# Moving the per-token norm factor of the feed-forward up branch from the hidden activations to the down-projection output

A Trainium2 kernel in raw Bass, reviewed for correctness before it was run.

## The reference

~~~python
import math
import jax, jax.numpy as jnp
from jax import lax
import numpy as np
D_MODEL = 1024
BATCH = 1
SEQ = 512
DEPTH = 1
DEC_BATCH = 8
DEC_SEQ = 8
PAST_LEN = 4096
PAGE_SIZE = 128
EPS = 1e-6
D_FF = ((8 * D_MODEL // 3 + 127) // 128) * 128
GLA_WIDTH = D_MODEL // 2
GLA_HEADS = 4
GLA_DV = GLA_WIDTH // GLA_HEADS
GLA_DK = GLA_DV // 2
GLA_QK_WIDTH = GLA_HEADS * GLA_DK
GLA_GATE_RANK = 16
GLA_TAU = 16.0
GLA_CHUNK = 16
S5_WIDTH = D_MODEL - GLA_WIDTH
S5_P = 16
S5_GROUPS = S5_WIDTH // S5_P
S5_N = 64
S5_DT_MIN = 0.001
S5_DT_MAX = 0.1
MIX_WIDTH = GLA_WIDTH + S5_WIDTH
CROSS_HEADS = 4
CROSS_DH = D_MODEL // CROSS_HEADS
MEM_LEN = 256
IN_SIZES = (GLA_QK_WIDTH, GLA_QK_WIDTH, GLA_WIDTH, GLA_GATE_RANK, GLA_WIDTH, S5_WIDTH)
IN_WIDTH = sum(IN_SIZES)
SPLIT_POINTS = tuple(int(s) for s in np.cumsum(IN_SIZES)[:-1])
kernel_name = "hymba_gla_s5_macaron_decode_step"
def rms_norm(x, g):
    xf = x.astype(jnp.float32)
    y = xf * lax.rsqrt(jnp.mean(xf * xf, axis=-1, keepdims=True) + EPS)
    return (y * g.astype(jnp.float32)).astype(x.dtype)
def swiglu(x, w_gu, w_down):
    g, u = jnp.split(x @ w_gu, 2, axis=-1)
    return (jax.nn.silu(g) * u) @ w_down
def gla_recurrence(q, k, v, log_a, s0):
    bsz, t, h, _ = q.shape
    dv = v.shape[-1]
    n_chunks = -(-t // GLA_CHUNK)
    pad = n_chunks * GLA_CHUNK - t
    def to_chunks(a):
        a = jnp.pad(a, ((0, 0), (0, pad), (0, 0), (0, 0)))
        return a.reshape(bsz, n_chunks, GLA_CHUNK, h, a.shape[-1]).transpose(1, 0, 3, 2, 4)
    qc, kc, vc, lc = to_chunks(q), to_chunks(k), to_chunks(v), to_chunks(log_a)
    bc = jnp.cumsum(lc, axis=3)
    causal = jnp.tril(jnp.ones((GLA_CHUNK, GLA_CHUNK), dtype=bool))[:, :, None]
    def step(s, inp):
        qi, ki, vi, bi = inp
        o_inter = jnp.einsum('bhtd,bhde->bhte', qi * jnp.exp(bi), s)
        rel = bi[:, :, :, None, :] - bi[:, :, None, :, :]
        decay = jnp.exp(jnp.where(causal, rel, -jnp.inf))
        scores = jnp.einsum('bhtd,bhsd,bhtsd->bhts', qi, ki, decay)
        o_intra = jnp.einsum('bhts,bhse->bhte', scores, vi)
        b_last = bi[:, :, -1:, :]
        s_new = jnp.exp(b_last[:, :, 0, :])[..., None] * s + jnp.einsum(
            'bhsd,bhse->bhde', ki * jnp.exp(b_last - bi), vi)
        return s_new, o_inter + o_intra
    s_final, o = lax.scan(step, s0, (qc, kc, vc, bc))
    o = o.transpose(1, 0, 3, 2, 4).reshape(bsz, n_chunks * GLA_CHUNK, h, dv)[:, :t]
    return o, s_final
def s5_discretise(lambda_re, lambda_im, log_dt, b_re, b_im):
    lr = lambda_re.astype(jnp.float32)
    li = lambda_im.astype(jnp.float32)
    dt = jnp.exp(log_dt.astype(jnp.float32))[:, None]
    mag = jnp.exp(dt * lr)
    ab_re = mag * jnp.cos(dt * li)
    ab_im = mag * jnp.sin(dt * li)
    den = lr * lr + li * li
    coef_re = ((ab_re - 1.0) * lr + ab_im * li) / den
    coef_im = (ab_im * lr - (ab_re - 1.0) * li) / den
    br = b_re.astype(jnp.float32)
    bi = b_im.astype(jnp.float32)
    bb_re = coef_re[..., None] * br - coef_im[..., None] * bi
    bb_im = coef_re[..., None] * bi + coef_im[..., None] * br
    return ab_re, ab_im, bb_re, bb_im
def complex_affine_combine(e1, e2):
    a1r, a1i, b1r, b1i = e1
    a2r, a2i, b2r, b2i = e2
    return (a2r * a1r - a2i * a1i,
            a2r * a1i + a2i * a1r,
            a2r * b1r - a2i * b1i + b2r,
            a2r * b1i + a2i * b1r + b2i)
def s5_mixer(u, x0_re, x0_im, lambda_re, lambda_im, log_dt, b_re, b_im, c_re, c_im, d_skip, w_glu, b_glu):
    ab_re, ab_im, bb_re, bb_im = s5_discretise(lambda_re, lambda_im, log_dt, b_re, b_im)
    bu_re = jnp.einsum('btgp,gnp->btgn', u, bb_re)
    bu_im = jnp.einsum('btgp,gnp->btgn', u, bb_im)
    first_re = bu_re[:, :1] + (ab_re * x0_re - ab_im * x0_im)[:, None]
    first_im = bu_im[:, :1] + (ab_re * x0_im + ab_im * x0_re)[:, None]
    bu_re = jnp.concatenate([first_re, bu_re[:, 1:]], axis=1)
    bu_im = jnp.concatenate([first_im, bu_im[:, 1:]], axis=1)
    a_re = jnp.broadcast_to(ab_re, bu_re.shape)
    a_im = jnp.broadcast_to(ab_im, bu_im.shape)
    _, _, xr, xi = lax.associative_scan(complex_affine_combine, (a_re, a_im, bu_re, bu_im), axis=1)
    y = (jnp.einsum('btgn,gpn->btgp', xr, c_re.astype(jnp.float32))
         - jnp.einsum('btgn,gpn->btgp', xi, c_im.astype(jnp.float32))
         + d_skip.astype(jnp.float32) * u)
    z = jax.nn.gelu(y)
    out = z * jax.nn.sigmoid(jnp.einsum('btgp,gpq->btgq', z, w_glu.astype(jnp.float32))
                             + b_glu.astype(jnp.float32))
    return out, xr[:, -1], xi[:, -1]
def memory_kv(mem, g_mem, w_ckv):
    bsz = mem.shape[0]
    k, v = jnp.split(rms_norm(mem, g_mem) @ w_ckv, 2, axis=-1)
    return (k.reshape(bsz, MEM_LEN, CROSS_HEADS, CROSS_DH),
            v.reshape(bsz, MEM_LEN, CROSS_HEADS, CROSS_DH))
def cross_attend(xn, mem_k, mem_v, w_cq, w_co):
    bsz, t, _ = xn.shape
    q = (xn @ w_cq).reshape(bsz, t, CROSS_HEADS, CROSS_DH)
    s = jnp.einsum('bthd,bmhd->bhtm', q, mem_k).astype(jnp.float32) * (CROSS_DH ** -0.5)
    p = jax.nn.softmax(s, axis=-1).astype(mem_v.dtype)
    o = jnp.einsum('bhtm,bmhd->bthd', p, mem_v).reshape(bsz, t, D_MODEL)
    return o @ w_co
def trunk_layer(x, s_gla0, s5_re0, s5_im0, mem_k, mem_v, w):
    bsz, t, _ = x.shape
    f32 = jnp.float32
    h = x + 0.5 * swiglu(rms_norm(x, w['g_ffn1']), w['w_ffn1_gu'], w['w_ffn1_down'])
    u = rms_norm(h, w['g_mix'])
    q, k, v, zg, r, us5 = jnp.split(u @ w['w_in'], SPLIT_POINTS, axis=-1)
    q = q.reshape(bsz, t, GLA_HEADS, GLA_DK).astype(f32) * (GLA_DK ** -0.5)
    k = k.reshape(bsz, t, GLA_HEADS, GLA_DK).astype(f32)
    v = v.reshape(bsz, t, GLA_HEADS, GLA_DV).astype(f32)
    log_a = jax.nn.log_sigmoid(zg.astype(f32) @ w['w_gla_gate'].astype(f32)
                               + w['b_gla_gate'].astype(f32)) / GLA_TAU
    log_a = log_a.reshape(bsz, t, GLA_HEADS, GLA_DK)
    o, s_gla = gla_recurrence(q, k, v, log_a, s_gla0.astype(f32))
    o = rms_norm(o, w['g_gla_out']) * jax.nn.silu(r.reshape(bsz, t, GLA_HEADS, GLA_DV).astype(f32))
    o_s5, s5_re, s5_im = s5_mixer(
        us5.reshape(bsz, t, S5_GROUPS, S5_P).astype(f32), s5_re0.astype(f32), s5_im0.astype(f32),
        w['s5_lambda_re'], w['s5_lambda_im'], w['s5_log_dt'], w['s5_b_re'], w['s5_b_im'],
        w['s5_c_re'], w['s5_c_im'], w['s5_d'], w['s5_w_glu'], w['s5_b_glu'])
    mix = jnp.concatenate([o.reshape(bsz, t, GLA_WIDTH), o_s5.reshape(bsz, t, S5_WIDTH)], axis=-1)
    h = h + mix.astype(x.dtype) @ w['w_out']
    h = h + cross_attend(rms_norm(h, w['g_cross']), mem_k, mem_v, w['w_cq'], w['w_co'])
    h = h + 0.5 * swiglu(rms_norm(h, w['g_ffn2']), w['w_ffn2_gu'], w['w_ffn2_down'])
    return h, s_gla, s5_re, s5_im
def setup_inputs(seed: int = 0) -> dict:
    key = jax.random.key(seed)
    ks = iter(jax.random.split(key, 48))
    f32 = jnp.float32
    def nrm(shape, scale):
        return jax.random.normal(next(ks), shape, f32) * scale
    def gain(shape):
        return jnp.ones(shape, f32) + nrm(shape, 0.02)
    L = DEPTH
    inp = {}
    inp['x_prompt'] = nrm((BATCH, SEQ, D_MODEL), 1.0)
    inp['x_sample'] = nrm((DEC_BATCH, DEC_SEQ, D_MODEL), 1.0)
    inp['state_gla'] = nrm((L, DEC_BATCH, GLA_HEADS, GLA_DK, GLA_DV), 1.0)
    inp['state_s5_re'] = nrm((L, DEC_BATCH, S5_GROUPS, S5_N), 0.1)
    inp['state_s5_im'] = nrm((L, DEC_BATCH, S5_GROUPS, S5_N), 0.1)
    inp['cache_mem_k'] = nrm((L, DEC_BATCH, MEM_LEN, CROSS_HEADS, CROSS_DH), 1.0)
    inp['cache_mem_v'] = nrm((L, DEC_BATCH, MEM_LEN, CROSS_HEADS, CROSS_DH), 1.0)
    inp['mem_prompt'] = nrm((BATCH, MEM_LEN, D_MODEL), 1.0)
    inp['g_ffn1'] = gain((L, D_MODEL))
    inp['w_ffn1_gu'] = nrm((L, D_MODEL, 2 * D_FF), D_MODEL ** -0.5)
    inp['w_ffn1_down'] = nrm((L, D_FF, D_MODEL), D_FF ** -0.5)
    inp['g_mix'] = gain((L, D_MODEL))
    inp['w_in'] = nrm((L, D_MODEL, IN_WIDTH), D_MODEL ** -0.5)
    inp['w_gla_gate'] = nrm((L, GLA_GATE_RANK, GLA_QK_WIDTH), GLA_GATE_RANK ** -0.5)
    inp['b_gla_gate'] = nrm((L, GLA_QK_WIDTH), 0.1)
    inp['g_gla_out'] = gain((L, GLA_DV))
    inp['s5_lambda_re'] = -0.5 + nrm((L, S5_GROUPS, S5_N), 0.01)
    inp['s5_lambda_im'] = (math.pi * jnp.broadcast_to(jnp.arange(S5_N, dtype=f32), (L, S5_GROUPS, S5_N))
                           + nrm((L, S5_GROUPS, S5_N), 0.01))
    inp['s5_log_dt'] = jax.random.uniform(next(ks), (L, S5_GROUPS), f32,
                                          math.log(S5_DT_MIN), math.log(S5_DT_MAX))
    inp['s5_b_re'] = nrm((L, S5_GROUPS, S5_N, S5_P), (2.0 * S5_P) ** -0.5)
    inp['s5_b_im'] = nrm((L, S5_GROUPS, S5_N, S5_P), (2.0 * S5_P) ** -0.5)
    inp['s5_c_re'] = nrm((L, S5_GROUPS, S5_P, S5_N), (2.0 * S5_N) ** -0.5)
    inp['s5_c_im'] = nrm((L, S5_GROUPS, S5_P, S5_N), (2.0 * S5_N) ** -0.5)
    inp['s5_d'] = nrm((L, S5_GROUPS, S5_P), 1.0)
    inp['s5_w_glu'] = nrm((L, S5_GROUPS, S5_P, S5_P), S5_P ** -0.5)
    inp['s5_b_glu'] = nrm((L, S5_GROUPS, S5_P), 0.1)
    inp['w_out'] = nrm((L, MIX_WIDTH, D_MODEL), MIX_WIDTH ** -0.5)
    inp['g_cross'] = gain((L, D_MODEL))
    inp['g_mem'] = gain((L, D_MODEL))
    inp['w_cq'] = nrm((L, D_MODEL, D_MODEL), D_MODEL ** -0.5)
    inp['w_ckv'] = nrm((L, D_MODEL, 2 * D_MODEL), D_MODEL ** -0.5)
    inp['w_co'] = nrm((L, D_MODEL, D_MODEL), D_MODEL ** -0.5)
    inp['g_ffn2'] = gain((L, D_MODEL))
    inp['w_ffn2_gu'] = nrm((L, D_MODEL, 2 * D_FF), D_MODEL ** -0.5)
    inp['w_ffn2_down'] = nrm((L, D_FF, D_MODEL), D_FF ** -0.5)
    inp['g_final'] = gain((D_MODEL,))
    return inp
def reference(x_prompt, x_sample, state_gla, state_s5_re, state_s5_im, cache_mem_k, cache_mem_v,
              mem_prompt, g_ffn1, w_ffn1_gu, w_ffn1_down, g_mix, w_in, w_gla_gate, b_gla_gate,
              g_gla_out, s5_lambda_re, s5_lambda_im, s5_log_dt, s5_b_re, s5_b_im, s5_c_re, s5_c_im,
              s5_d, s5_w_glu, s5_b_glu, w_out, g_cross, g_mem, w_cq, w_ckv, w_co, g_ffn2,
              w_ffn2_gu, w_ffn2_down, g_final):
    bp = x_prompt.shape[0]
    f32 = jnp.float32
    hp, hs = x_prompt, x_sample
    gla_p, re_p, im_p, mk_p, mv_p = [], [], [], [], []
    gla_s, re_s, im_s = [], [], []
    for l in range(DEPTH):
        w = {
            'g_ffn1': g_ffn1[l], 'w_ffn1_gu': w_ffn1_gu[l], 'w_ffn1_down': w_ffn1_down[l],
            'g_mix': g_mix[l], 'w_in': w_in[l], 'w_gla_gate': w_gla_gate[l], 'b_gla_gate': b_gla_gate[l],
            'g_gla_out': g_gla_out[l], 's5_lambda_re': s5_lambda_re[l], 's5_lambda_im': s5_lambda_im[l],
            's5_log_dt': s5_log_dt[l], 's5_b_re': s5_b_re[l], 's5_b_im': s5_b_im[l],
            's5_c_re': s5_c_re[l], 's5_c_im': s5_c_im[l], 's5_d': s5_d[l], 's5_w_glu': s5_w_glu[l],
            's5_b_glu': s5_b_glu[l], 'w_out': w_out[l], 'g_cross': g_cross[l], 'w_cq': w_cq[l],
            'w_co': w_co[l], 'g_ffn2': g_ffn2[l], 'w_ffn2_gu': w_ffn2_gu[l], 'w_ffn2_down': w_ffn2_down[l],
        }
        mk, mv = memory_kv(mem_prompt, g_mem[l], w_ckv[l])
        hp, sg, sr, si = trunk_layer(
            hp,
            jnp.zeros((bp, GLA_HEADS, GLA_DK, GLA_DV), f32),
            jnp.zeros((bp, S5_GROUPS, S5_N), f32),
            jnp.zeros((bp, S5_GROUPS, S5_N), f32),
            mk, mv, w)
        gla_p.append(sg); re_p.append(sr); im_p.append(si); mk_p.append(mk); mv_p.append(mv)
        hs, sg, sr, si = trunk_layer(hs, state_gla[l], state_s5_re[l], state_s5_im[l],
                                     cache_mem_k[l], cache_mem_v[l], w)
        gla_s.append(sg); re_s.append(sr); im_s.append(si)
    y_prompt = rms_norm(hp, g_final)
    y_sample = rms_norm(hs, g_final)
    return (y_prompt, y_sample,
            jnp.stack(gla_p), jnp.stack(re_p), jnp.stack(im_p), jnp.stack(mk_p), jnp.stack(mv_p),
            jnp.stack(gla_s), jnp.stack(re_s), jnp.stack(im_s))
_drawn_inputs = setup_inputs
def setup_inputs(seed=0):
    import zlib
    import numpy as np
    out = dict(_drawn_inputs(seed))
    spreads = {}
    factors = {'g_ffn1': 5.317,
     'g_gla_out': 36.258,
     's5_lambda_re': 63.246,
     's5_c_re': 28.823,
     's5_c_im': 27.763,
     's5_b_glu': 89.583,
     'g_cross': 31.514,
     'g_mem': 7.47,
     'g_ffn2': 7.599,
     'g_final': 25.48,
     's5_w_glu': 3.209}
    for name, (base, spread) in spreads.items():
        noise = np.random.default_rng([zlib.crc32(name.encode()), seed]).standard_normal(out[name].shape)
        drawn = base * np.exp(spread * noise) if base else spread * noise
        out[name] = __import__('jax').numpy.asarray(drawn.astype(out[name].dtype))
    for name, factor in factors.items():
        out[name] = (out[name] * factor).astype(out[name].dtype)
    return out
~~~

## The kernel before

This version passed the check below.

Parts that the change does not touch are left out, as marked.

~~~python
import math
from contextlib import ExitStack
import concourse.bass as bass
from concourse import mybir
F32 = mybir.dt.float32
F32R = mybir.dt.float32r
I32 = mybir.dt.int32
ALU = mybir.AluOpType
ACT = mybir.ActivationFunctionType
AX = mybir.AxisListType.X
P = 128
D = 1024
KD = D // P
TP, NB, BT = 512, 8, 8
TS = NB * BT
T = TP + TS
TH = T // 2
NT = (T + P - 1) // P
F = 2816
FT = F // P
FGROUPS = (8, 8, 6)
EPS = 1e-6
H, DK, DV, RANK = 4, 64, 128, 16
TAU = 16.0
CH = 64
LEVELS = (1, 2, 4, 8, 16, 32)
NCH = TP // CH
# ... lines 28 to 31 left out
M = 256
CD = 256
TWO_PI = 6.283185307179586
PI_A, PI_B = 6.28125, 0.0019350051879882812
PI_C = TWO_PI - PI_A - PI_B
LN2_HI, LN2_LO = 0.693359375, -2.12194440054690581e-4
ROUND = 12582912.0
MW = 10752
C_ID, C_SCAN, C_MASK, C_CHUNK, C_BATCH = 0, P, P + T, P + T + 7 * CH, P + T + 7 * CH + C5P
C_END = C_BATCH + NB
G_FFN1, G_MIX, G_CROSS, G_FFN2, G_FINAL, G_MEM = range(6)
def hymba_kernel(nc, A, O, consts):
    with ExitStack() as ctx:
        def sb(name, shape, dt=F32):
            return ctx.enter_context(nc.sbuf_tensor(name, shape, dt))
        def alias(name, floats, dt=F32):
            with nc.sbuf_tensor(name, [P, floats], dt) as t:
                return t
        sems = {}
        def S(name):
            if name not in sems:
                sems[name] = ctx.enter_context(nc.semaphore(name))
# ... lines 54 to 75 left out
        R = sb("R", [P, T])
        gua = sb("gua", [P, 3, T])
        gs, us, act = (gua[:, i, :] for i in range(3))
        mst = sb("mst", [P, 24])
        ARr = alias("ARr", 16 * T + MW, F32R)
        AR = sb("AR", [P, 16 * T + MW])
        PR = AR[:, 0:16 * T].rearrange("p (f t) -> p f t", t=T)
        MM = AR[:, 16 * T:16 * T + MW]
# ... lines 84 to 93 left out
        PS = ctx.enter_context(nc.psum_tensor("PS", [P, 8, 512], F32))
# ... lines 95 to 105 left out
        QP = view(Hs, 0, 2, T)
        KS = PR[:, 6:8, :]
        TOT = {1: zb, 2: gs.rearrange("p (f n) -> p f n", f=2), 4: view(MM, 10384, 2, T // 4), 8: view(MM, 8896, 2, T // 8),
# ... lines 109 to 113 left out
        GATE_ROWS = (0, 32, 64, 112)
# ... lines 115 to 122 left out
        QM = view(MM, 9168, 2, NB, TS)
# ... lines 124 to 128 left out
        CA = view(MM, 0, G, L5 + 1, P5)
# ... lines 130 to 136 left out
        TT = view(Hs, 4096, G, P)
# ... lines 138 to 144 left out
        WT = view(AR, 5120, G, L5, P5)
# ... lines 146 to 153 left out
        UT = AR[0:C5, 8 * T:8 * T + 4096].rearrange("p (g s q) -> p g s q", g=G, s=L5)
# ... lines 155 to 158 left out
        XS = view(AR, 12 * T, G, C5)
        keep5 = view(AR, 12 * T, G, C5P)
        wglu = view(Hs, 8704, 4, P)
        zT = view(Hs, 4608, 4, T)
        sig, sog = (view(MM, 1280, T), us), (gs, act)
        s1o = view(MM, 8448, 3, P)
        Snew = view(AR, 4 * T, 2, NB, DV)
        KVT = view(MM, 0, 16, M)
        KVN = view(MM, 4096, 2, 2 * D)
# ... lines 168 to 173 left out
        PT = view(AR, 8 * T, H, 2, TP)
        KB = [view(Hs, 2048 * i, 2, D) for i in range(4)]
        KB += [view(Xs, 4096, 2, D), view(Xs, 6144, 2, D), KB[0], KB[1]]
        VB = [KB[2], KB[3], KB[4], KB[5], view(MM, 0, 2, D), view(MM, 2048, 2, D), view(AR, 2048, 2, D), KB[4]]
        KBT = [[view(Hs, 8192, 2, M), view(Hs, 8704, 2, M), view(AR, 8704, 2, M), view(MM, 10240, 2, M)],
# ... lines 179 to 186 left out
        ROWS = dict(prompt=(1, 2, 4, 5), decode=(3, 6))
        EXPS = dict(prompt=(4, 8, 13, 17), decode=(9, 18))
        TURNS = dict(prompt=(1, 2, 3, 5), decode=(4, 6))
        HK, PLAIN = KD // 2, {(1, 0): 4, (2, 0): 2, (1, 2): FGROUPS[2]}
# ... lines 191 to 205 left out
        YB = (4, 6, 0, 2, 4)
# ... lines 207 to 220 left out
        def ffn(which):
            f0 = 0
            for i, nf in enumerate(FGROUPS):
                add("gu", A[f"w_ffn{which}_gu"], 2 * nf, KD, 0, (f0 * P, F + f0 * P, P), f0=f0 + (which - 1) * FT,
                    seven=2 * PLAIN.get((which, i), 0))
                add("down", A[f"w_ffn{which}_down"], KD, nf, f0 * P, (0, P, 2 * P),
                    norm=(1 if which == 1 else 4) if i == 2 else None, half=True)
                f0 += nf
        ffn(1)
        add("proj", A["w_in"], 8, KD, 0, [D + RANK + (4 + i) * P for i in range(4)] + [i * P for i in range(4)])
        add("proj", A["w_in"], 8, KD, 0, [(4 + i) * P for i in range(4)] + [D + RANK + i * P for i in range(4)])
        add("kv", A["w_ckv"], 16, KD, 0, (0, P, 2 * P))
        add("down", A["w_out"], KD, KD, 0, (0, P, 2 * P), norm=2, half=False)
        add("q", A["w_cq"], KD, KD, 0, (0, P, 2 * P))
        add("down", A["w_co"], KD, KD, 0, (0, P, 2 * P), norm=3, half=False)
        ffn(2)
        W_IN, KV, W_OUT, W_Q, W_O, FFN2 = 6, 8, 9, 10, 11, 12
# ... lines 238 to 241 left out
        FIRST_UNIT = [0]
# ... lines 243 to 255 left out
        def before(v):
            return blocks[units[v]][0]["f0"] + tile_of(v)
        gain_of = {0: G_FFN1, 1: G_MIX, 2: G_CROSS, 3: G_FFN2, 4: G_FINAL}
        s_load, s_const = S("s_load"), S("s_const")
# ... lines 260 to 270 left out
        ss, rt, r_ready = S("ss"), S("rt"), S("r_ready")
        g_scaled, g_act, hid, hid_hi, hid_lo = (S(n) for n in (
            "g_scaled", "g_act", "hid", "hid_hi", "hid_lo"))
        gla_out, s5_out, kv_out = S("gla_out"), S("s5_out"), S("kv_out")
        y_out = S("y_out")
        POINT = {name: i + 1 for names in (
# ... lines 277 to 411 left out
        def _(e):
# ... lines 413 to 429 left out
            TTT, TSC = e.tensor_tensor, e.tensor_scalar
# ... lines 431 to 491 left out
            def s5_parameters():
# ... lines 493 to 521 left out
                own(TTT(BV, BV, tb, ALU.subtract))
                e.sem_inc(S("pool_points"), 1)
            def s5_tables():
                dt, dr, th, mag, r8, sn, cs, lr, li, t0, t1, t2, fr, fi = (sm[:, i, :] for i in range(14))
# ... lines 526 to 551 left out
                own(TSC(sg[64:128], sg[64:128], -1.0, None, ALU.mult))
                e.sem_inc(S("pool_points"), 1)
            def plain_lows(i):
                for v in range(FIRST_UNIT[i], FIRST_UNIT[i + 1]):
# ... lines 556 to 605 left out
        def _(e):
# ... lines 607 to 740 left out
            def seven_group(i, within=None, each=None):
# ... lines 742 to 744 left out
                for b in range(KD):
                    if b == 0:
                        e.wait_ge(S("c_ok"), 2 * v + 1)
                    elif b == 1:
                        e.wait_ge(S("e_ok"), 4 * v + 4)
                    dense(groups[gi]["n0"] + b, b % 2, groups[gi]["K"], yh, yl, ready=(hid_lo, groups[gi - 1]["f0"]) if b == 0 else None,
                          each=each if b == KD - 1 else None)
                    if within and b == 3:
# ... lines 753 to 765 left out
            dense_group(4, xh, xl)
            dense_group(5, yh, yl, ready=(hid_lo, groups[4]["f0"]))
            s5_matrices()
            def gate_rank(k0):
# ... lines 770 to 907 left out
            TURN_K = (6, 7, 1, 3, 6)
# ... lines 909 to 1043 left out
            MIXED = (4, 5, 6, 7, 0, 2, 1, 3)
# ... lines 1045 to 1235 left out
        def _(e):
            mark = Mark(e)
            def conv(n):
                if n >= len(blocks) or n in sevens:
                    return
                K = blocks[n][0]["K"]
# ... lines 1242 to 1308 left out
            def unit(v):
# ... lines 1310 to 1322 left out
                e.wait_ge(g_scaled, before(v) + 1)
                e.wait_ge(hid, before(v))
                e.activation(act[:], gs[:], ACT.Silu).then_inc(g_act, 1)
            def hidden_high(v):
                e.wait_ge(hid, before(v) + 1)
                e.activation(yh[:, tile_of(v), :], us[:], ACT.Copy).then_inc(hid_hi, 1)
            def hidden(i, n, par, g):
                if par == 0:
                    e.wait_ge(g_scaled, i + (g["f0"] + 1))
                    e.activation(act[:], gs[:], ACT.Silu).then_inc(g_act, 1)
                else:
                    e.wait_ge(hid, i + (g["f0"] + 1))
                    e.activation(chunk(yh, i), us[:], ACT.Copy).then_inc(hid_hi, 1)
            def second_half_high():
                e.wait_ge(S("kept_ok"), 2)
# ... lines 1338 to 1434 left out
            def cross(r):
# ... lines 1436 to 1440 left out
                for a in (0, 64):
                    e.activation(dw[64 - a:128 - a], d[a:a + 64, :, 0:C5P], ACT.Copy).then_inc(S("dw_ok"), 1)
            def swap(half):
                gg = slice(16 * half, 16 * half + 16)
                e.wait_ge(S("dve_points"), POINT["scan_ok"])
                e.activation(zin[0:64, gg, :], zz[64:128, gg, :], ACT.Copy).then_inc(S("swap_a"), 1)
# ... lines 1447 to 1641 left out
            values_high(7)
            e.wait_ge(kv_out, 64)
            n0 = groups[W_O]["n0"]
            for k in range(KD):
                conv(n0 + k + 2)
                if k:
                    tokens_high(k - 1, base=4 * HK)
                e.wait_ge(ps_free, seq(n0 + k) + 3)
                norm_in(3, k // 2, k % 2)
                if k < HK:
                    gained(k, G_FFN2)
            n0 = groups[FFN2]["n0"]
            for b in range(4):
                i = b // 2
                if b == 0:
                    rms(3)
                    tokens_high(KD - 1, base=4 * HK)
                conv(n0 + b + 2)
                if b == 2:
                    high_gate(FIRST_FFN2)
                elif b == 3:
                    high_sums(FIRST_FFN2)
                hidden(i, n0 + b, b % 2, groups[FFN2])
            e.wait_ge(S("t_lo"), 2 * HK)
            e.wait_ge(acc_ready, 24)
            for i in range(2, 5):
                seven_group(i)
            e.wait_ge(ss, 5)
            e.activation(yst[:, 0, :], bank(1, NT), ACT.Sqrt, bias=eps[:]).then_inc(rt, 1)
            e.wait_ge(S("yst_ok"), 1)
            for j, at in ((1, 2), (3, 3)):
                e.wait_ge(S("y_tr"), at)
                e.activation(yo[:, j, :], bank(YB[j], D), ACT.Copy, scale=yst[:, 0, j:j + 1]).then_inc(S("yo_a"), 1)
            e.wait_ge(S("y_tr"), 5)
            e.activation(yo[0:TS, 4, D // 2:D], bank(YB[4] + 1, D // 2, rows=TS), ACT.Copy, scale=yst[0:TS, 0, 4:5]).then_inc(S("yo_a"), 1)
            e.wait_ge(S("yo_a"), 2)
            e.dma_start(O["y_p"][0, 3 * P:4 * P, :], yo[:, 3, :]).then_inc(y_out, 16)
            e.wait_ge(S("yo_a"), 3)
            e.wait_ge(S("yo_d"), 3)
            e.dma_start(O["y_s"].rearrange("b t d -> (b t) d"), yo[0:TS, 4, :]).then_inc(y_out, 16)
            e.wait_ge(s5_out, 16 * 6)
            e.wait_ge(gla_out, 64)
        @block.vector
        def _(e):
            mark = Mark(e)
            TTT, TSC, STT, CP = e.tensor_tensor, e.tensor_scalar, e.scalar_tensor_tensor, e.tensor_copy
            def own(ins):
                mark(ins, "dve_own")
            def point(ins, value):
                ins.then_inc(S("dve_points"), 1)
                e.wait_ge(S("dve_points"), value)
            def conv(n):
                if n >= len(blocks) or n in sevens:
                    return
                K = blocks[n][0]["K"]
                e.wait_ge(w_hi, seq(n) + 1)
                TTT(wl[:, n % 2, 0:K * P], raw[:, n % 4, 0:K * P], wh[:, n % 2, 0:K * P].bitcast(F32), ALU.subtract).then_inc(w_lo, 1)
            def group(gi, body, hook=None, after=None):
                g = groups[gi]
                for i in range(g["n"]):
                    n = g["n0"] + i
                    if hook and i == 0:
                        if not gi:
                            conv(2)
                        hook()
                        if gi:
                            conv(n + 2)
                    e.wait_ge(mm_done, seq(n) + 3)
                    body(i // 2, n, i % 2)
                    if n == 0:
                        conv(3)
                    elif not (hook and i == 0) and n != 1:
                        conv(n + 2)
                    if after:
                        after(i // 2, n, i % 2)
            def halves(b):
                return PS[:, b:b + 2, 0:TH]
            def two(ap):
                return ap.rearrange("p (a t) -> p a t", a=2)
            def norm_in(m, i, par):
                k = i * 2 + par
                if m < 4:
                    e.wait_ge(x_hi, i * 2 + (8 * m + par + 1))
                    STT(chunk(xl, k), chunk(h, k), gains[:, gain_of[m], bass.ds(k, 1)], chunk(xh, k).bitcast(F32),
                        ALU.mult, ALU.subtract).then_inc(x_lo, 1)
            def inverse(root, square, tmp, name):
                own(e.reciprocal(root, root))
                newton(root, square, tmp, name)
            def newton(root, square, tmp, name):
                own(STT(tmp, root, -0.5, root, ALU.mult, ALU.mult))
                own(STT(tmp, square, EPS, tmp, ALU.add, ALU.mult))
                mark(STT(root, tmp, 1.5, root, ALU.add, ALU.mult), name)
            def rms(m):
                if m == 0:
                    e.wait_ge(S("xsq_ok"), NT)
                    own(TSC(row_means, mst[:, 0:NT], 1.0 / D, None, ALU.mult))
                    e.wait_ge(rt, 1)
                    inverse(roots, row_means, row_tmp, "dve_own")
                    for j in range(NT):
                        w = min(P, T - j * P)
                        TSC(xdiag[0:w, j * P:j * P + w], ident[0:w, 0:w], roots[0:w, j:j + 1], float(D), ALU.mult, ALU.mult).then_inc(S("xdiag_ok"), 1)
                    e.wait_ge(ss, 1)
                    mark(CP(R[:], bank(4, T)), "r_ready")
                    return
                e.wait_ge(rt, m + 1)
                newton(R[:], bank(4, T), gs[:], "r_ready")
            def down(g):
                def body(i, n, par):
                    k = i * 2 + par
                    hk = chunk(h, k)
                    STT(two(hk), halves(2 * par), 0.5 if g["half"] else 1.0, two(hk), ALU.mult, ALU.add).then_inc(ps_free, 1)
                return body
            def normed(g):
                def after(i, n, par):
                    e.wait_ge(ps_free, seq(n) + 3)
                    norm_in(g["norm"], i, par)
                return after if g["norm"] is not None else None
            def down_group(gi, hook=None):
                group(gi, down(groups[gi]), hook=hook, after=normed(groups[gi]))
            def raw_half(n, a):
                return raw[:, n % 4, 512 * a:512 * a + 512]
            def sum_of(j, v):
                g, u = units[v], units[v] + 1
                if j == S1:
                    e.wait_ge(raw_in[g % 4], 16 * (g // 4 + 1))
                    e.wait_ge(raw_in[u % 4], 16 * (u // 4 + 1))
                    if v:
                        e.wait_ge(S("lo_s"), 2 * v - 1)
                    ins = TTT(bank(4, 512), raw_half(u, 0), raw_half(u, 1), ALU.add)
                elif j == S2:
                    e.wait_ge(S("sum_ok"), 4 * v + 1)
                    ins = TTT(bank(5, 512), bank(4, 512), raw_half(g, 0), ALU.add)
                elif j == S3:
                    if v:
                        e.wait_ge(S("lo_s"), 2 * v)
                    ins = TTT(view(MM, 10240, 512), raw_half(g, 0), raw_half(u, 0), ALU.add)
                else:
                    e.wait_ge(S("sum_ok"), 4 * v + 2)
                    ins = TTT(bank(6, 512), bank(5, 512), raw_half(g, 1), ALU.add)
                ins.then_inc(S("sum_ok"), 1)
            def low_sums(v):
                e.wait_ge(S("hi_ok"), 4 * v + 2)
                TTT(operands(v, S1, 3, 1), sums124, operands(v, S1, 3, 0).bitcast(F32), ALU.subtract).then_inc(S("lo_s"), 1)
            def low_last(v):
                e.wait_ge(S("hi_ok"), 4 * v + 3)
                TTT(operand(v, S3, 1), sum3, operand(v, S3, 0).bitcast(F32), ALU.subtract).then_inc(S("lo_s"), 1)
            def tokens_low(k, base=0):
                kk = k % HK
                e.wait_ge(S("t_hi"), base + k + 1)
                if k < HK:
                    TTT(tok_l[:, kk, 0, :], tok_f[:, kk, 0, :], tok_hf[:, kk, 0, :], ALU.subtract).then_inc(S("t1_lo"), 1)
                else:
                    TTT(tok_l[:, kk, 1:4, :], tok_f[:, kk, 1:4, :], tok_hf[:, kk, 1:4, :], ALU.subtract).then_inc(S("t_lo"), 1)
            def token_sums(k, which=G_FFN1):
                kk, gain = k % HK, gains[:, which, k:k + 1]
                if k == HK:
                    mark.n["t_sum"] = HK if which == G_FFN1 else 5 * HK
                if k < HK:
                    e.wait_ge(S("xg_ok"), k + (1 if which == G_FFN1 else HK + 1))
                    TTT(tok_f[:, k, 0, :], xg[:, k, 0:TH], xg[:, k, TH:T], ALU.subtract).then_inc(S("t_sum"), 1)
                else:
                    mark(STT(tok_f[:, kk, 1, :], h[:, k, TH:T], gain, xg[:, kk, TH:T], ALU.mult, ALU.subtract), "t_sum")
                    mark(STT(tok_f[:, kk, 2, :], tok_f[:, kk, 1, :], -1.0, xg[:, kk, 0:TH], ALU.mult, ALU.subtract), "t_sum")
                    STT(tok_f[:, kk, 3, :], h[:, k, 0:TH], gain, tok_f[:, kk, 2, :], ALU.mult, ALU.add).then_inc(S("t_sum"), 1)
                    mark.n["t_sum"] += 1
            def finish(v):
                e.wait_ge(S("pr_done"), 7 * v + 7)
                e.wait_ge(S("e_ok"), 4 * v + 4)
                TTT(two(us[:]), two(sq[:, 1, :]), bank(u_bank(v), TH)[:, None, :].broadcast_to([P, 2, TH]), ALU.subtract).then_inc(S("c_ok"), 1)
                e.wait_ge(S("c_ok"), 2 * v + 2)
                own(TTT(us[:], us[:], R[:], ALU.mult))
                e.wait_ge(g_act, before(v) + 1)
                TTT(us[:], us[:], act[:], ALU.mult).then_inc(hid, 1)
            def hidden_low(v):
                f = tile_of(v)
                e.wait_ge(hid, before(v) + 1)
                e.wait_ge(hid_hi, before(v) + 1)
                TTT(yl[:, f, :], us[:], yh[:, f, :].bitcast(F32), ALU.subtract).then_inc(hid_lo, 1)
            def unit(v):
                nxt, going = after(v), v not in FIRST_UNIT
                if nxt:
                    sum_of(S1, nxt)
                low_last(v)
                if nxt:
                    for j in (S2, S3, S4):
                        sum_of(j, nxt)
                else:
                    conv(units[v] + 2)
                if going:
                    finish(v - 1)
                low_sums(nxt) if nxt else conv(units[v] + 3)
                if going:
                    hidden_low(v - 1)
                e.wait_ge(S("pr_done"), 7 * v + 5)
                e.wait_ge(S("e_ok"), 4 * v + 3)
                e.wait_ge(g_act, before(v))
                TTT(two(gs[:]), two(sq[:, 0, :]), halves(1), ALU.add).then_inc(S("c_ok"), 1)
                e.wait_ge(S("c_ok"), 2 * v + 1)
                TTT(gs[:], gs[:], R[:], ALU.mult).then_inc(g_scaled, 1)
            def hidden(i, n, par, g):
                if par == 0:
                    TTT(two(gs[:]), halves(6 if n == 2 else 0), two(R[:]), ALU.mult).then_inc(g_scaled, 1)
                    e.wait_ge(g_scaled, i + (g["f0"] + 1))
                    e.sem_inc(ps_free, 1)
                else:
                    TTT(two(us[:]), halves(2), two(R[:]), ALU.mult).then_inc(ps_free, 1)
                    e.wait_ge(ps_free, seq(n) + 3)
                    e.wait_ge(g_act, i + (g["f0"] + 1))
                    TTT(us[:], us[:], act[:], ALU.mult).then_inc(hid, 1)
            def second_half_low():
                e.wait_ge(S("kept_ok"), 4)
                for i in range(2):
                    TTT(xl[:, 2 * i:2 * i + 2, TH:T], kept[i], xh[:, 2 * i:2 * i + 2, TH:T].bitcast(F32), ALU.subtract).then_inc(S("kept_ok"), 1)
            def plain_low(i, n, par, g):
                if par:
                    e.wait_ge(hid, i + (g["f0"] + 1))
                    e.wait_ge(hid_hi, i + (g["f0"] + 1))
                    TTT(chunk(yl, i), us[:], chunk(yh, i).bitcast(F32), ALU.subtract).then_inc(hid_lo, 1)
            def seven_group(i, within=None):
                for v in range(FIRST_UNIT[i], FIRST_UNIT[i + 1]):
                    unit(v)
                finish(v)
                hidden_low(v)
                g = groups[groups.index(seven_groups[i]) + 1]
                for b in range(KD):
                    n = g["n0"] + b
                    e.wait_ge(mm_done, seq(n) + 3)
                    STT(two(h[:, b, :]), halves(2 * (b % 2)), 0.5, two(h[:, b, :]), ALU.mult, ALU.add).then_inc(ps_free, 1)
                    if n == len(blocks) - 1:
                        e.wait_ge(ps_free, seq(n) + 3)
                        TSC(yy[:, b, :], h[:, b, :], gains[:, G_FINAL, b:b + 1], None, ALU.mult).then_inc(S("yy_v"), 1)
                    if b < KD - 2 or i in (1, 4):
                        conv(n + 2)
                    if i in (0, 2, 3):
                        if b == KD - 3:
                            for j in (S1, S2, S3, S4):
                                sum_of(j, v + 1)
                        elif b == KD - 2:
                            low_sums(v + 1)
                    if i == 1 and b == 2:
                        second_half_low()
                    if within and b == 4:
                        within()
            def parameters_turned():
                e.wait_ge(S("lam_mm"), 2)
                mark(CP(sm[:, 7:9, :], bank(4, 2, G)), "prep_in")
                own(TTT(sm[:, 12:14, :], sm[:, 7:9, :], sm[:, 7:9, :], ALU.mult))
                own(TTT(sm[:, 14, :], sm[:, 12, :], sm[:, 13, :], ALU.add))
                mark(e.reciprocal(sm[:, 14, :], sm[:, 14, :]), "prep_in")
                mark(CP(gains[:, 1:, :].rearrange("p i k -> p (i k)"), bank(7, 5 * KD, at=KD)), "prep_in")
            def matrix_step(o):
                out, U, V, p_r, p_i, n = ((WT, Bb, BV, prr, pir, L5), (CA, cU, cV, pr, pi, L5 + 1))[o // 12]
                gg = slice(8 * (o // 3 % 4), 8 * (o // 3 % 4) + 8)
                tv = bank(4, 8, n, P5)
                def over_j(t):
                    return t[:, gg, None, :].broadcast_to([P, 8, n, P5])
                def over_q(t):
                    return t[:, gg, :][:, :, :, None].broadcast_to([P, 8, n, P5])
                if o == 0:
                    e.wait_ge(S("pool_points"), POINT["bb_ok"])
                e.wait_ge(S("s5_mat"), o)
                if o % 3 == 0:
                    ins = TTT(out[:, gg], over_j(U), over_q(p_r), ALU.mult)
                elif o % 3 == 1:
                    ins = TTT(tv, over_j(V), over_q(p_i), ALU.mult)
                else:
                    ins = TTT(out[:, gg], out[:, gg], tv, ALU.add)
                ins.then_inc(S("s5_mat"), 1)
            def third_group(i, n, par):
                plain_low(i, n, par, groups[4])
                first = 2 * i + par + (max(0, i - 2) if not par else max(0, i - 1))
                matrix_step(first)
                if not par and i >= 2:
                    matrix_step(first + 1)
            def third_down(i, n, par):
                normed(groups[5])(i, n, par)
                matrix_step(16 + 2 * i + par)
            def s5_turned():
                e.wait_ge(S("pe_points"), POINT["c_mm"])
                cc = bank(5, G, P5)
                mark(CP(cU[0:64], cc[0:64]), "prep_in")
                mark(TSC(cU[64:128], cc[64:128], -1.0, None, ALU.mult), "prep_in")
                mark(TSC(cV[0:64], cc[64:128], -1.0, None, ALU.mult), "prep_in")
                mark(TSC(cV[64:128], cc[0:64], -1.0, None, ALU.mult), "prep_in")
                e.wait_ge(S("pe_points"), POINT["x0_mm"])
                mark(CP(x0, bank(6, NB, G)), "prep_in")
                mark(CP(x0s, bank(6, NB, G, at=256)), "prep_in")
            e.sem_inc(w_lo, 2)
            e.sem_inc(mm_done, 2)
            e.sem_inc(ps_free, 2)
            e.wait_ge(S("lam_mm"), 1)
            mark(CP(gains[:, G_FFN1, :], bank(1, KD)), "prep_in")
            for k in range(KD):
                xt = bank(2 + 2 * (k % 3), T)
                if k % 2 == 0:
                    e.wait_ge(x_ev[0], k // 2 + 1)
                e.wait_ge(x_hi, k + 1)
                STT(xl[:, k, :], h[:, k, :] if k % 2 == 0 else xt, gains[:, G_FFN1, k:k + 1], xh[:, k, :].bitcast(F32),
                    ALU.mult, ALU.subtract).then_inc(x_lo, 1)
                if k % 2:
                    CP(h[:, k, :], xt).then_inc(x_ev[1], 1)
                if k == 0:
                    conv(0)
                if k == 6:
                    conv(1)
            conv(2)
            rms(0)
            for n in range(8):
                if n == 7:
                    low_sums(0)
                e.wait_ge(mm_done, seq(n) + 3)
                hidden(n // 2, n, n % 2, groups[0])
                if n != 1:
                    conv(n + 3 if n == 0 else n + 2)
                if n == 0:
                    for k in range(HK):
                        token_sums(k)
                elif n == 1:
                    for k in range(HK):
                        tokens_low(k)
                elif n < 6:
                    tokens_low(n + 2)
                plain_low(n // 2, n, n % 2, groups[0])
                if 0 < n < 5:
                    token_sums(n + 3)
                if n == 3:
                    parameters_turned()
                elif n == 6:
                    for j in (S1, S2, S3, S4):
                        sum_of(j, 0)
            seven_group(0)
            seven_group(1, within=s5_turned)
            group(4, lambda i, n, par: hidden(i, n, par, groups[4]), after=third_group)
            group(5, down(groups[5]), after=third_down)
            for r in range(1, 8, 2):
                e.wait_ge(S("win_mm"), r + 1)
                mark(CP(Win[:, 4 * r:4 * r + 4, :], bank(5, 4, P)), "s5_v")
            e.wait_ge(S("pe_points"), POINT["kt_mm"])
# ... lines 1980 to 1985 left out
            point(TTT(wzg, wzg, gains[:, G_MIX, :][:, :, None].broadcast_to([P, KD, RANK]), ALU.mult), POINT["wzg_ok"])
            def proj(f0, scales):
                def body(i, n, par):
                    f = i * 2 + (f0 + par)
                    TTT(two(chunk(PR, f)), halves(2 * par), two(R[:]), ALU.mult).then_inc(ps_free, 1)
                return body
            def one_col(t, j):
                return t[:, :, j:j + 1].rearrange("p g a -> p (g a)")
            def rotate(r):
# ... lines 1995 to 2002 left out
                mark(TTT(s1[:, :, gg].rearrange("p b g -> p g b"), d[:, :, C5P:C5], s1[:, :, gg].rearrange("p b g -> p g b"), ALU.add), "d_ok")
            def rotate_back(half):
                gg = slice(16 * half, 16 * half + 16)
                own(CP(zin[64:128, gg], zz[0:64, gg]))
                e.wait_ge(S("swap_a"), half + 1)
                own(TTT(zin[:, gg], zin[:, gg], sg[:, gg], ALU.mult))
                own(TTT(zz[:, gg], zz[:, gg], tc[:, gg], ALU.mult))
# ... lines 2010 to 2015 left out
            def beside(b):
                if b == 3:
                    e.wait_ge(S("cst_in"), 48)
                    e.wait_ge(S("pe_points"), POINT["zg_mm"])
                    point(TTT(two(zg), PS[:, 6:8, 0:TH], two(R[:]), ALU.mult), POINT["zg_ok"])
                elif b == 4:
                    e.wait_ge(S("tt_in"), 16 * L5)
# ... lines 2023 to 2044 left out
                elif b == 10:
                    rotate_back(1)
                    own(TTT(sm[:, 14, :], one_col(zz, C5P - 1), one_col(zin, C5P - 1), ALU.subtract))
                    e.sem_inc(S("dve_points"), 1)
                elif b == 11:
                    e.wait_ge(S("ln_ok"), 1)
                    point(STT(zt, zb, 0.0, zt, ALU.min, ALU.subtract), POINT["sp_ok"])
                elif b == 12:
                    e.wait_ge(S("pe_points"), POINT["s1_mm"])
# ... lines 2054 to 2073 left out
                elif b == 14:
                    for k in range(KD):
                        e.wait_ge(S("memx_hi"), k + 1)
                        STT(ml[:, k, :], bank(4 + k % 4, M), gains[:, G_MEM, k:k + 1], mh[:, k, :].bitcast(F32),
                            ALU.mult, ALU.subtract).then_inc(S("memx_lo"), 1)
                        if k == 3:
# ... lines 2080 to 2085 left out
            def advance(r):
                hs = LEVELS[r - 1]
                TL = T if hs <= 4 else TP
# ... lines 2089 to 2107 left out
            for b in range(16):
# ... lines 2109 to 2112 left out
                e.wait_ge(mm_done, seq(n) + 3)
                TTT(two(PR[:, b, :]), halves(2 * (b % 2)), two(R[:]), ALU.mult).then_inc(ps_free, 1)
                if b:
                    conv(n + 2)
                beside(b)
            def chunk_states(f):
                e.wait_ge(S("kv_mm"), f + 1)
                for c in range(NCH):
# ... lines 2121 to 2123 left out
                    else:
                        e.wait_ge(S("st_ok"), NCH * f + c)
                        ins = STT(Sall[:, f, c + 1, :], Sall[:, f, c, :], TOT[64][:, f, c:c + 1], part, ALU.mult, ALU.add)
                    ins.then_inc(S("st_ok"), 1)
            def part_of(B):
# ... lines 2129 to 2146 left out
            def gated_outputs(hh):
                if hh == 0:
                    e.wait_ge(S("rs_ok"), H)
                    e.wait_ge(S("ot_mm"), 1)
                    STT(og[:, :, TP:T], bank(2, H, TS), ggla[:, 0:1], PR[:, 12:16, TP:T], ALU.mult, ALU.mult).then_inc(S("og_ok"), 1)
                for m in (2 * hh, 2 * hh + 1):
                    hd = (0, 2, 1, 3)[m]
                    e.wait_ge(S("ot_mm"), m + 2)
                    STT(og[:, hd, 0:TP], bank(4 + m, TP), ggla[:, 0:1], PR[:, 12 + hd, 0:TP], ALU.mult, ALU.mult).then_inc(S("og_ok"), 1)
                for m in (2 * hh, 2 * hh + 1):
                    split_mix(m)
# ... lines 2158 to 2189 left out
            def sample_states(k):
                e.wait_ge(S("pe_points"), POINT["kvs_mm"])
                f, b0 = k // 2, (k % 2) * 4
                for b in range(b0, b0 + 4):
                    STT(Snew[:, f, b, :], S0[:, f, b, :], TOT[8][:, f, TP // BT + b:TP // BT + b + 1],
                        PS[:, 4 + 2 * f + b // 4, (b % 4) * DV:(b % 4 + 1) * DV], ALU.mult, ALU.add).then_inc(S("snew_ok"), 1)
            n0 = groups[W_OUT]["n0"]
            for i in range(KD):
                n = n0 + i
                e.wait_ge(mm_done, seq(n) + 3)
                if i == 0:
                    e.wait_ge(ps_free, seq(n) + 2)
                STT(two(h[:, i, :]), halves(2 * (n % 2)), 1.0, two(h[:, i, :]), ALU.mult, ALU.add).then_inc(ps_free, 1)
                conv(n + 2)
                if i < 4:
                    sample_states(i)
                e.wait_ge(ps_free, seq(n) + 3)
                norm_in(2, i // 2, i % 2)
            def proj(f0):
                def body(i, n, par):
                    f = i * 2 + (f0 + par)
                    TTT(two(chunk(PR, f)), halves(2 * par), two(R[:]), ALU.mult).then_inc(ps_free, 1)
                return body
            def keep_memory(i, n, par):
# ... lines 2214 to 2223 left out
            def prompt_probs(r):
                e.wait_ge(S("exp_ok"), EXPS["prompt"][r])
                own(e.reciprocal(att[:, 12:16], att[:, 8:12]))
                for hd in range(H):
                    own(TSC(pp[:, hd, :], pp[:, hd, :], att[:, 12 + hd:13 + hd], None, ALU.mult))
                e.sem_inc(S("p_ok"), 1)
            def prompt_turned(r):
                e.wait_ge(S("pt_mm"), TURNS["prompt"][r])
# ... lines 2232 to 2240 left out
            def decode_turned(c):
                e.wait_ge(S("pt_mm"), TURNS["decode"][c])
                e.wait_ge(S("pool_points"), POINT["ptz_zero"])
                for q in range(4):
                    own(CP(PTz[:, :, :, 4 * c + q, BT * q:BT * q + BT], bank(2, 2, H, 4, BT)[:, :, :, q, :]))
                e.sem_inc(S("pt_ok"), 1)
            def keep_keys(b):
                if b >= 2:
# ... lines 2249 to 2303 left out
            for k in range(KD):
                n = n0 + k
                e.wait_ge(mm_done, seq(n) + 3)
                STT(two(h[:, k, :]), halves(2 * (k % 2)), 1.0, two(h[:, k, :]), ALU.mult, ALU.add).then_inc(ps_free, 1)
                conv(n + 2)
                if k:
# ... lines 2310 to 2339 left out
_INS = ["x_prompt", "x_sample", "state_gla", "state_s5_re", "state_s5_im", "cache_mem_k", "cache_mem_v", "mem_prompt",
# ... lines 2341 to 2343 left out
_OUTS = [("y_p", (1, TP, D)), ("y_s", (NB, BT, D)), ("gla_p", (1, 1, H, DK, DV)), ("s5_re_p", (1, 1, G, N5)),
# ... lines 2345 to 2358 left out
def kernel(**inputs):
# ... lines 2360 to 2365 left out
    for name in _INS:
        a = _np.ascontiguousarray(inputs[name])
        arrays[f"in_{name}"] = a
        A[name] = nc.dram_tensor(f"in_{name}", a.shape, _mybir.dt.from_np(a.dtype), kind="ExternalInput").ap()
    c = constants()
    arrays["in_constants"] = c
    consts = nc.dram_tensor("in_constants", c.shape, _mybir.dt.float32, kind="ExternalInput").ap()
    for name, shape in _OUTS:
        O[name] = nc.dram_tensor(f"out_{name}", shape, _mybir.dt.float32, kind="ExternalOutput").ap()
# ... lines 2375 to 2378 left out
~~~

## The change

The norm factor `R` is constant for a token, so it commutes with the down projection's sum over features. The change stops multiplying the up branch by `R` in `finish` and `hidden`, and multiplies each down-projection result by `R` just before it is added to `h`. In `hidden` the up result then goes from PSUM straight into the product with the Silu output. The `act` tile, idle once the last hidden tile of a group is made, serves as the scratch for the scaled down result.

~~~diff
--- before.py
+++ after.py
@@ -1748,9 +1748,13 @@
             def down(g):
                 def body(i, n, par):
                     k = i * 2 + par
                     hk = chunk(h, k)
-                    STT(two(hk), halves(2 * par), 0.5 if g["half"] else 1.0, two(hk), ALU.mult, ALU.add).then_inc(ps_free, 1)
+                    if g["half"]:
+                        mark(TTT(two(act[:]), halves(2 * par), two(R[:]), ALU.mult), "d_scaled")
+                        STT(hk, act[:], 0.5, hk, ALU.mult, ALU.add).then_inc(ps_free, 1)
+                    else:
+                        STT(two(hk), halves(2 * par), 1.0, two(hk), ALU.mult, ALU.add).then_inc(ps_free, 1)
                 return body
             def normed(g):
                 def after(i, n, par):
                     e.wait_ge(ps_free, seq(n) + 3)
@@ -1808,9 +1812,8 @@
                 e.wait_ge(S("pr_done"), 7 * v + 7)
                 e.wait_ge(S("e_ok"), 4 * v + 4)
                 TTT(two(us[:]), two(sq[:, 1, :]), bank(u_bank(v), TH)[:, None, :].broadcast_to([P, 2, TH]), ALU.subtract).then_inc(S("c_ok"), 1)
                 e.wait_ge(S("c_ok"), 2 * v + 2)
-                own(TTT(us[:], us[:], R[:], ALU.mult))
                 e.wait_ge(g_act, before(v) + 1)
                 TTT(us[:], us[:], act[:], ALU.mult).then_inc(hid, 1)
             def hidden_low(v):
                 f = tile_of(v)
@@ -1843,12 +1846,12 @@
                     TTT(two(gs[:]), halves(6 if n == 2 else 0), two(R[:]), ALU.mult).then_inc(g_scaled, 1)
                     e.wait_ge(g_scaled, i + (g["f0"] + 1))
                     e.sem_inc(ps_free, 1)
                 else:
-                    TTT(two(us[:]), halves(2), two(R[:]), ALU.mult).then_inc(ps_free, 1)
+                    e.wait_ge(g_act, i + (g["f0"] + 1))
+                    TTT(two(us[:]), halves(2), two(act[:]), ALU.mult).then_inc(ps_free, 1)
                     e.wait_ge(ps_free, seq(n) + 3)
-                    e.wait_ge(g_act, i + (g["f0"] + 1))
-                    TTT(us[:], us[:], act[:], ALU.mult).then_inc(hid, 1)
+                    e.sem_inc(hid, 1)
             def second_half_low():
                 e.wait_ge(S("kept_ok"), 4)
                 for i in range(2):
                     TTT(xl[:, 2 * i:2 * i + 2, TH:T], kept[i], xh[:, 2 * i:2 * i + 2, TH:T].bitcast(F32), ALU.subtract).then_inc(S("kept_ok"), 1)
@@ -1865,9 +1868,10 @@
                 g = groups[groups.index(seven_groups[i]) + 1]
                 for b in range(KD):
                     n = g["n0"] + b
                     e.wait_ge(mm_done, seq(n) + 3)
-                    STT(two(h[:, b, :]), halves(2 * (b % 2)), 0.5, two(h[:, b, :]), ALU.mult, ALU.add).then_inc(ps_free, 1)
+                    mark(TTT(two(act[:]), halves(2 * (b % 2)), two(R[:]), ALU.mult), "d_scaled")
+                    STT(h[:, b, :], act[:], 0.5, h[:, b, :], ALU.mult, ALU.add).then_inc(ps_free, 1)
                     if n == len(blocks) - 1:
                         e.wait_ge(ps_free, seq(n) + 3)
                         TSC(yy[:, b, :], h[:, b, :], gains[:, G_FINAL, b:b + 1], None, ALU.mult).then_inc(S("yy_v"), 1)
                     if b < KD - 2 or i in (1, 4):
~~~

## The check

The check is the build for the chip, then a run in the instruction-level simulator with its race detector on. The run must end, and the outputs must be finite and agree with the reference within bounds. The ways it can end:

A. it passes
B. a data race: two accesses to the same memory (SBUF, PSUM or DRAM) that nothing orders, a PSUM bank conflict among them
C. a semaphore race: a wait that different increments can meet, or an increment or clear that is not ordered with a wait and can change what the wait sees
D. deadlock or hang: instructions wait on each other for ever, whether the build finds the cycle, the simulator stops, or the run times out
E. NaN or inf turns up in an output or on the way
F. wrong values: finite, but they differ from the reference by more than the check allows
G. a read of memory that was never written or still holds another tile's data, or an access out of bounds
H. the build refuses the kernel: no space, an operand or instruction that the hardware rules do not allow, or a check of the builder such as low-precision accumulation
I. the chip stops the program with an error

## The review, before the run

**Algebra.** The old value was `(silu(gR)·uR) @ Wd`, and the new one is `((silu(gR)·u) @ Wd)·R`. The gate still gets its `R` in `unit` and in `hidden` with `par == 0`. Every feed-forward down path is covered: `down` with `g["half"]` (group 5) and the loop in `seven_group`. `w_out` and `w_co` have `half=False` and stay unscaled. The down blocks go through `dense`, so no token halves are mixed before the scale. The larger `us` only shifts exponents in the high/low split.

**Life of `R`.** Group 5 now reads `R` later than before. The next `R` needs sums over the finished `h`, which follow `ps_free`. That count is raised by the `STT`, issued after the `d_scaled` wait on the `TTT` that reads `R`. Safe. After the last feed-forward group the visible tail uses `yst`, not `R`.

**`hidden`.** The `g_act` wait now stands before the PSUM read. The Silu needs only `g_scaled`, raised one block earlier, so delaying `ps_free` closes no cycle. `us` is written once, `e.wait_ge(ps_free, seq(n) + 3)` waits for that write, then `e.sem_inc(hid, 1)` fires. There is still one `ps_free` per block and one `hid` per tile.

**`finish`.** The removed `own` call took its own increment with it. The remaining product is ordered by `c_ok` at `2 * v + 2` and by `g_act`.

**Operands.** Each new `TTT` has one PSUM input. `act`, `R` and `h[:, b, :]` are all `[P, T]`, and `two()` is applied as on `gs`. `d_scaled` reaches at most 46.

**First write of `act` in a down group.** In a seven-group the last reader is `TTT(us[:], us[:], act[:], ALU.mult).then_inc(hid, 1)`, and `hidden_low(v)` waits on that `hid` before the loop. Safe.

**Next Silu into `act`.** ScalarE waits on `g_scaled`, raised by a Vector instruction issued after the last down `STT`. In-order completion on Vector covers it. The base already leans on that when `us` is reused behind the `c_ok` wait.

**`act` from trip to trip, the place that deserves the least trust.** In `seven_group`, trip b does three things:
- `mark(TTT(two(act[:]), ...), "d_scaled")` writes `act`, and the mark waits for that write.
- `STT(h[:, b, :], act[:], 0.5, ...)` reads `act` and raises `ps_free`.
- Trip b+1 writes the same `act` again.

The mark covers write-then-read. Nothing on Vector waits for the `STT` of trip b before the `TTT` of trip b+1:
- `mm_done` for block n+1 does not help. The two PSUM pairs alternate and `ps_free` starts at 2, so that block needs only block n−1 freed.
- `conv(n + 2)` waits on `w_hi` and raises `w_lo` for a later block.
- The `ps_free` wait in this loop runs only for `n == len(blocks) - 1`.
- The `sum_of` calls, which do wait on a later Vector instruction, run only at `b == KD - 3`, and only for i in (0, 2, 3).

So for b = 0 to 4 in all five seven-groups, one instruction's read and the next trip's write of `act` have no semaphore between them. The old in-place `STT` on distinct `h[:, b, :]` had no shared scratch.

The base does guard this kind of reuse. `sum_of(S3, nxt)` waits on `lo_s` at `2 * v` only so that Vector's own `low_last` has finished reading `sum3`. S1 waits at `2 * v - 1` for `low_sums`. Group 5 is safe by luck of its hook, because `normed` waits `ps_free` at `seq(n) + 3` before the next trip.

On silicon the Vector engine drains between operations, so the values would probably be right. The Trainium skill's VectorE page reports measured stale data only for a same-engine read after write. The question is whether the detector accepts program order alone for a read followed by a write. The explicit `lo_s` waits suggest that it does not.

**Not visible.** `kept` and the squares scratch might alias `act`. `kept` has to survive the units that use `act`, so this is unlikely.

Chances: A 39, B 50, C 2, D 2, E 1, F 3, G 1, H 2, I 0.

Forecast: B.

## The result

The version failed with a data race.

~~~text
RaceCondition: Single-core race (core 0)
WRITE(gua) without proper synchronization with prior op READ(gua) which is DVE instruction #121, but this WRITE is only synchronized with DVE instructions through #120.
Prior Instruction I-14106 : DVE TensorScalarPtr wait:S[d_scaled]>=1 out=[dt.float32@h_set:[[4608, 128], [1, 576]]] in=[dt.float32@gua_set+1152:[[1728, 128], [1, 576]], 0.5, dt.float32@h_set:[[4608, 128], [1, 576]]] op0=AluOpType.mult reverse0=False op1=AluOpType.add reverse1=False apply_transpose=False is_tensor_scalar_addr=False is_scalar_tensor_tensor=True is_tensor_tensor_scan=False negate_second_output=False  update:S[ps_free]++1
Current Instruction I-14110 : DVE TensorTensor wait:S[mm_done]>=12 out=[dt.float32@gua_set+1152:[[1728, 128], [1, 576]]] in=[dt.float32@PS_set+1024:[[4096, 128], [512, 2], [1, 288]], dt.float32@R_set:[[576, 128], [1, 576]]] op=AluOpType.mult  update:S[d_scaled]++1
~~~

## The repair

A later version passed the same check. Against the failing version:

~~~diff
--- before.py
+++ after.py
@@ -1744,18 +1744,19 @@
                     mark(CP(R[:], bank(4, T)), "r_ready")
                     return
                 e.wait_ge(rt, m + 1)
                 newton(R[:], bank(4, T), gs[:], "r_ready")
             def down(g):
                 def body(i, n, par):
                     k = i * 2 + par
                     hk = chunk(h, k)
                     if g["half"]:
+                        e.wait_ge(ps_free, seq(n) + 2)
                         mark(TTT(two(act[:]), halves(2 * par), two(R[:]), ALU.mult), "d_scaled")
                         STT(hk, act[:], 0.5, hk, ALU.mult, ALU.add).then_inc(ps_free, 1)
                     else:
                         STT(two(hk), halves(2 * par), 1.0, two(hk), ALU.mult, ALU.add).then_inc(ps_free, 1)
                 return body
             def normed(g):
                 def after(i, n, par):
                     e.wait_ge(ps_free, seq(n) + 3)
                     norm_in(g["norm"], i, par)
@@ -1863,18 +1864,19 @@
             def seven_group(i, within=None):
                 for v in range(FIRST_UNIT[i], FIRST_UNIT[i + 1]):
                     unit(v)
                 finish(v)
                 hidden_low(v)
                 g = groups[groups.index(seven_groups[i]) + 1]
                 for b in range(KD):
                     n = g["n0"] + b
                     e.wait_ge(mm_done, seq(n) + 3)
+                    e.wait_ge(ps_free, seq(n) + 2)
                     mark(TTT(two(act[:]), halves(2 * (b % 2)), two(R[:]), ALU.mult), "d_scaled")
                     STT(h[:, b, :], act[:], 0.5, h[:, b, :], ALU.mult, ALU.add).then_inc(ps_free, 1)
                     if n == len(blocks) - 1:
                         e.wait_ge(ps_free, seq(n) + 3)
                         TSC(yy[:, b, :], h[:, b, :], gains[:, G_FINAL, b:b + 1], None, ALU.mult).then_inc(S("yy_v"), 1)
                     if b < KD - 2 or i in (1, 4):
                         conv(n + 2)
                     if i in (0, 2, 3):
                         if b == KD - 3:
~~~

## Which parts matter

Each of these was run through the same check:

- only the part of the repair at lines 1753 to 1753 (from `mark(TTT(two(act[:]), halves(2 * par), two(R[:]), ALU.mult), "d_scaled`) of the failing version: failed with a data race, as before
- only the part of the repair at lines 1872 to 1872 (from `mark(TTT(two(act[:]), halves(2 * (b % 2)), two(R[:]), ALU.mult), "d_sc`) of the failing version: passed the check

## Why

**The fault.** `act` is `gua[:, 2, :]` with `T` = 576. It starts at 2 × 576 = 1152, which is the `gua_set+1152` of both instructions in the message. In the down loop of `seven_group` the change makes it the scratch of every trip:

- `mark(TTT(two(act[:]), halves(2 * (b % 2)), two(R[:]), ALU.mult), "d_scaled")` writes it.
- `STT(h[:, b, :], act[:], 0.5, h[:, b, :], ALU.mult, ALU.add).then_inc(ps_free, 1)` reads it.
- The next trip writes the same bytes again.

**The trips.** The prior instruction carries `wait:S[d_scaled]>=1`. `seven_group(0)` is the first code on Vector to mark `d_scaled`, so this is the `STT` of its trip b = 0. The current instruction reads `PS_set+1024`, which is bank 2 with banks of 512 floats, so its b is odd. Its wait is `S[mm_done]>=12`. With `seq(n) + 3` = 12 the block has sequence number 9, the one after the block of trip 0 (number 8). It is trip b = 1.

**The order that is missing.** The mark orders the write of trip 0 before its read, since the `STT` waits on `d_scaled`. No visible line then waits for the `STT` before trip 1 writes. `ps_free` starts at 2, and the block with number s raises it to s + 3, so the `STT` of trip 0 raises it to 11.

The PSUM pairs alternate, so block 9 needs only block 7 freed, which is `ps_free` 10. The TensorE lines are left out, but the tool agrees that `mm_done` at 12 does not cover the read. `conv(n + 2)` between the trips waits on `w_hi`, which gives no order either. Hence the write is synchronized only through DVE #120 and the read is #121. That #120 is the marked `TTT` is an inference.

The detector does not accept program order on Vector for this read followed by a write. The version before had no such scratch, because each trip updated its own `h[:, b, :]` directly.

**The repair.** The line that cures it is `e.wait_ge(ps_free, seq(n) + 2)` in the `seven_group` loop. For trip 1 it waits for 9 + 2 = 11, exactly the value that the `STT` of trip 0 produces on completion. Every later trip waits on its predecessor's read in the same way. On trip 0 the wait is for 10, which the release of block 7 already gives. Run alone, this line passed the check.

It is a cure and not a silencing. A real completion wait is placed between the read and the write, and no access is hidden from the detector.

The same wait in `down` has nothing to do with the fault. Run alone, it failed with the same kind of race. It is redundant in group 5, where `third_down` calls `normed`, whose `e.wait_ge(ps_free, seq(n) + 3)` waits for the trip's own `STT`. That is the same number the next trip would wait for.

**Not settled.** The tool names one pair of instructions only. Which other trips and groups would have been reported is not run. The definitions of `mark` and `seq` are left out. Their behaviour is read from the waits in the message and from their use.

## On a chip

Probably only the checker objects. The Trainium skill describes the Vector queue as in order. Its VectorE page says that the next operation does not start until the pipe has drained, but also that one which is not held starts earlier, and the stale data it reports measuring is for a same-engine read after a write. Nothing shown measures a write after a read with no semaphore, so harmlessness is not proven.

## The review in hindsight

The review was right, and the deciding step was to follow `act` over two trips: "Nothing on Vector waits for the `STT` of trip b before the `TTT` of trip b+1". It then closed `mm_done` by the `ps_free` count, and used the `lo_s` waits in `sum_of` as evidence that the detector wants a semaphore for such reuse on Vector. It also rightly cleared group 5 through `normed`, which the runs of the two parts bear out.

One range is imprecise: "for b = 0 to 4 in all five seven-groups". In `seven_group(1)` the call `within()` at `b == 4` runs `s5_turned`, whose marks wait on later Vector instructions and so order trip 4 before trip 5.

In the other direction, no visible line orders trip 6 before trip 7 for i = 0 to 3. Trip 5 before trip 6 is likewise open for i = 1 and 4. The review's count for `d_scaled` is also off: six down groups of eight trips raise it to 48, not 46. None of this touches the reported pair.

## What to carry to other kernels

When an in-place update is split in two through a shared scratch tile, check the write after read from one trip to the next as well as the read after write inside a trip. A wait placed after the producer says nothing about the consumer. This race detector wants a wait or an explicit drain even between a read and a later write of the same bytes on the Vector engine. A count that the consumer already raises may serve: work out the value it reaches after the previous trip, check that no other increment can bring it there first, and wait for that.
